# A change to a kernel

A Trainium2 kernel in Tile for eight cores. Each change is traced through the code before it is run; then its result is given, and at the end why.

## The inputs

From the reference program:

~~~python
D_MODEL = 2048
BATCH = 1
SEQ = 256
DEPTH = 1
CHUNK = 64
RET_WIDTH = D_MODEL // 2
ATT_WIDTH = D_MODEL - RET_WIDTH
RET_HEADS = 8
ATT_HEADS = 8
RET_HEAD_DIM = RET_WIDTH // RET_HEADS
ATT_HEAD_DIM = ATT_WIDTH // ATT_HEADS
MIX_WIDTH = RET_WIDTH + ATT_WIDTH
IN_WIDTH = 4 * RET_WIDTH + 3 * ATT_WIDTH
LEFT_CHUNKS = 8
BAND = (LEFT_CHUNKS + 1) * CHUNK
REL_CLIP = 128
REL_SIZE = (CHUNK - 1) + REL_CLIP + 1
D_FF = 4 * D_MODEL
ROPE_BASE = 10000.0
EPS = 1e-6
GN_EPS = 1e-5
kernel_name = "hymba_retention_chunkattn_sqrelu_block"
_drawn_inputs = setup_float32
def setup_float32(seed: int = 0) -> dict:
    key = jax.random.key(0)
    ks = jax.random.split(key, 12)
    f32 = jnp.float32
    nrm = lambda k, shape, scale: jax.random.normal(k, shape, f32) * scale
    return {
        "x": jax.random.normal(ks[0], (BATCH, SEQ, D_MODEL), f32),
        "norm1_g": 1.0 + nrm(ks[1], (DEPTH, D_MODEL), 0.05),
        "w_in": nrm(ks[2], (DEPTH, D_MODEL, IN_WIDTH), D_MODEL ** -0.5),
        "ret_norm_g": 1.0 + nrm(ks[3], (DEPTH, RET_WIDTH), 0.05),
        "q_norm_g": 1.0 + nrm(ks[4], (DEPTH, ATT_HEAD_DIM), 0.05),
        "k_norm_g": 1.0 + nrm(ks[5], (DEPTH, ATT_HEAD_DIM), 0.05),
        "rel_bias": nrm(ks[6], (DEPTH, ATT_HEADS, REL_SIZE), 0.2),
        "w_out": nrm(ks[7], (DEPTH, MIX_WIDTH, D_MODEL), MIX_WIDTH ** -0.5),
        "norm2_g": 1.0 + nrm(ks[8], (DEPTH, D_MODEL), 0.05),
        "w_ff1": nrm(ks[9], (DEPTH, D_MODEL, D_FF), D_MODEL ** -0.5),
        "w_ff2": nrm(ks[10], (DEPTH, D_FF, D_MODEL), D_FF ** -0.5),
    }
def setup_float32(seed=0):
    import zlib
    import numpy as np
    out = dict(_drawn_inputs(seed))
    spreads = {}
    factors = {'ret_norm_g': 2.876, 'q_norm_g': 8.0, 'k_norm_g': 8.0, 'rel_bias': 3.01}
    for name, (base, spread) in spreads.items():
        noise = np.random.default_rng([zlib.crc32(name.encode()), seed]).standard_normal(out[name].shape)
        drawn = base * np.exp(spread * noise) if base else spread * noise
        out[name] = __import__('jax').numpy.asarray(drawn.astype(out[name].dtype))
    for name, factor in factors.items():
        out[name] = (out[name] * factor).astype(out[name].dtype)
    return out
def setup_inputs():
    return {k: jnp.asarray(v).astype(jnp.bfloat16) for k, v in setup_float32(0).items()}
~~~

## The kernel

This version passes the check below.

~~~python
import numpy as np
import ml_dtypes
import concourse.bass as bass
from concourse import mybir
BF = mybir.dt.bfloat16
F32 = mybir.dt.float32
ALU = mybir.AluOpType
ACTF = mybir.ActivationFunctionType
AX = mybir.AxisListType
NPBF = ml_dtypes.bfloat16
RANKS = ("core_a", "core_b", "hbm")
def input_shard_spec():
    return {
        "w_out": (None, None, RANKS),
        "w_ff1": (None, None, RANKS),
        "w_ff2": (None, None, RANKS),
        "norm2_g": (None, RANKS),
    }
def _tables():
    half = 64
    inv = 10000.0 ** (-np.arange(half, dtype=np.float64) / half)
    ang = inv[:, None] * np.arange(256)[None, :]
    cs = np.zeros((128, 2, 256), np.float32)
    cs[:64, 0] = np.cos(ang)
    cs[64:, 0] = np.cos(ang)
    cs[:64, 1] = np.sin(ang)
    cs[64:, 1] = -np.sin(ang)
    dec = np.zeros((4, 128, 2, 384), np.float32)
    pos = np.arange(256)
    ok = (pos[None, :] // 64) >= (pos[:, None] // 64)
    for h in range(8):
        lg = np.log1p(-np.exp2(-(5.0 + h)))
        m = np.exp(lg * np.abs(pos[:, None] - pos[None, :])) * ok * 128.0 ** -0.5
        dec[h // 2, :, h % 2, :256] = m[:128, :]
        dec[h // 2, :, h % 2, 256:] = m[128:, 128:]
    eye = np.eye(128, dtype=np.float32)
    mats = np.stack([eye, eye[::-1]], axis=1)
    row = np.zeros((1, 2, 128), np.float32)
    row[0, 0, :64] = 1.0
    row[0, 1, 64:] = -1e30
    return cs, dec, mats, row
def kernel(tc, ins, outs):
    nc = tc.nc
    G = [list(range(8))]
    cs_np, dec_np, mats_np, row_np = _tables()
    cs_d = nc.inline_tensor(cs_np.astype(NPBF), "rope_tab")
    dec_d = nc.inline_tensor(dec_np.astype(NPBF), "decay_tab")
    mats_d = nc.inline_tensor(mats_np.astype(NPBF), "mats_tab")
    row_d = nc.inline_tensor(row_np.astype(NPBF), "row_tab")
    r_d = nc.dram_tensor("rel_ext", [2, 384], BF, kind="Internal")
    x, out = ins["x"][0], outs[0][0]
    w_in = ins["w_in"][0]
    win_v = w_in.rearrange("(k p) (s h c) -> p k s h c", p=128, s=7, h=4)
    w1_v = ins["w_ff1"][0].rearrange("(k p) c -> p k c", p=128)
    w2_v = ins["w_ff2"][0].rearrange("(r i p) c -> p i r c", p=128, i=8)
    wo_v = ins["w_out"][0].rearrange("(k p) c -> p k c", p=128)
    with (
        tc.sbuf_pool(name="sb", bufs=1) as sb,
        tc.psum_pool(name="ps", bufs=1) as pp,
    ):
        def after(dma, op):
            tc.add_manual_dep(dma.ins, op.ins.name, mybir.DependencyInfo(mybir.DependencyClass.Sync, mybir.DependencyReason.DATA), reason="dma turn")
        def st(shape, dt, name):
            return sb.tile(shape, dt, name=name, tag=name)
        arm_tags = [0]
        def at(shape, dt, name):
            arm_tags[0] += 1
            return sb.tile(shape, dt, name=name, tag=f"arm{arm_tags[0]}")
        def acc(i, name):
            return pp.tile([128, 2, 256], F32, name=name, tag=f"A{i}")
        def misc(name, dt=F32, n=512):
            return pp.tile([128, n], dt, name=name, tag="B", bufs=3)
        xs = st([128, 2, 2048], BF, "xs")
        wih = [sb.tile([128, 8, 4, 256], BF, name=f"wi{i}", tag=f"big{i}") for i in range(2)]
        def wi(kt, s):
            return wih[kt // 8][:, kt % 8, s]
        wo = st([128, 16, 256], BF, "wo")
        w1 = st([128, 16, 1024], BF, "w1")
        x_v = x.rearrange("(b p) c -> p b c", p=128)
        def load_x(eng, c):
            eng.dma_start(out=xs[:, :, c * 512:(c + 1) * 512], in_=x_v[:, :, c * 512:(c + 1) * 512])
        with tc.manual_schedule(engines={mybir.EngineType.PE, mybir.EngineType.SP, mybir.EngineType.DVE, mybir.EngineType.Activation}):
            mats = st([128, 2, 128], BF, "mats")
            g1row = st([16, 128], BF, "g1row")
            load_x(nc.scalar, 0)
            nc.scalar.dma_start(out=mats[:], in_=mats_d[:])
            nc.scalar.dma_start(out=g1row[:], in_=ins["norm1_g"][0].rearrange("(k p) -> k p", p=128))
            nc.scalar.preload_act_table_set("natural_log_exp_and_others")
            idle = st([128, 512], BF, "idle")
            nc.vector.memset(idle[:], 1.0)
            pid = nc.partition_id()
            hp = nc.s_assert_within(pid >> 1, 0, 3, skip_runtime_bounds_check_because="pid is in range(8)")
            ident, flip = mats[:, 0], mats[:, 1]
            grow = st([6, 128], BF, "grow")
            rel = st([2, 192], BF, "rel")
            nc.gpsimd.dma_start(out=rel[:], in_=ins["rel_bias"][0].rearrange("(h j) r -> h j r", j=2)[bass.ds(hp, 1)].rearrange("o j r -> (o j) r"))
            nc.gpsimd.dma_start(out=grow[4:6], in_=ins["ret_norm_g"][0].rearrange("(h j p) -> h j p", p=128, j=2)[bass.ds(hp, 1)].rearrange("o j p -> (o j) p"))
            nc.gpsimd.dma_start(out=grow[0:1], in_=ins["q_norm_g"][:])
            nc.gpsimd.dma_start(out=grow[1:2], in_=ins["k_norm_g"][:])
            nc.gpsimd.dma_start(out=grow[2:4], in_=ins["norm2_g"][0].rearrange("(b p) -> b p", p=128))
            def spin(n, name):
                junk_ps = misc(name)
                for _ in range(n):
                    nc.tensor.matmul(junk_ps[:], idle[:, 0:128], idle[:], start=True, stop=True)
            ones = st([128, 128], BF, "ones")
            nc.vector.memset(ones[:], 1.0 / 128.0)
            ones_f = st([128, 128], F32, "ones_f")
            nc.vector.memset(ones_f[:], 1.0)
            eps = st([128, 2], F32, "eps")
            nc.vector.memset(eps[:, 0:1], 1e-5)
            nc.vector.memset(eps[:, 1:2], 1e-6)
            onecol = st([128, 1], BF, "onecol")
            nc.vector.memset(onecol[:], 1.0)
            g1f = st([128, 16], F32, "g1f")
            def gain1():
                g1_ps = pp.tile([128, 16], BF, name="g1_ps", tag="B", bufs=3)
                nc.tensor.transpose(g1_ps[:], g1row[:], mats[0:16, 0, 0:16])
                nc.vector.tensor_copy(g1f[:], g1_ps[:])
            gf = st([128, 7], F32, "gf")
            def gains():
                g_ps = pp.tile([128, 6], BF, name="g_ps", tag="B", bufs=3)
                nc.tensor.transpose(g_ps[:], grow[:], mats[0:6, 0, 0:6])
                nc.vector.tensor_copy(gf[:, 0:6], g_ps[:])
                nc.vector.scalar_tensor_tensor(gf[:, 6:7], gf[:, 0:1], 128.0 ** -0.5, gf[:, 1:2], ALU.mult, ALU.mult)
            rext = st([2, 384], BF, "rext")
            nc.gpsimd.tensor_copy(rext[:, 0:128], rel[:, 191:192].to_broadcast([2, 128]))
            nc.gpsimd.tensor_copy(rext[:, 128:319], rel[:, 190::-1])
            nc.gpsimd.tensor_copy(rext[:, 319:384], rel[:, 0:1].to_broadcast([2, 65]))
            nc.gpsimd.dma_start(out=r_d[:], in_=rext[:])
            r_ap = r_d[:]
            xT = st([128, 16, 256], BF, "xT")
            junk = st([128, 2, 512], BF, "junk")
            ss4 = st([128, 2, 4], F32, "ss4")
            rstd = st([128, 2], F32, "rstd")
            var_x = st([128, 2], F32, "var_x")
            rb = st([128, 256], F32, "rb")
            mix = st([128, 2, 256], BF, "mix")
            xo = st([128, 2, 256], BF, "xo")
            def flip_x(c):
                for k2 in range(2):
                    tp = pp.tile([128, 2, 256], BF, name=f"tp{c}{k2}", tag="B", bufs=3)
                    for j in range(2):
                        kt = 4 * c + 2 * k2 + j
                        for b in range(2):
                            nc.tensor.transpose(tp[:, j, b * 128:(b + 1) * 128], xs[:, b, kt * 128:(kt + 1) * 128], ident)
                    for j in range(2):
                        kt = 4 * c + 2 * k2 + j
                        if j == 0 or c == 0:
                            nc.vector.tensor_scalar(xT[:, kt], tp[:, j], g1f[:, kt:kt + 1], None, ALU.mult)
                        else:
                            nc.scalar.mul(xT[:, kt], tp[:, j], g1f[:, kt:kt + 1])
            def squares(c):
                for b in range(2):
                    nc.scalar.activation(junk[:, b], xs[:, b, c * 512:(c + 1) * 512], ACTF.Square, accum_out=ss4[:, b, c:c + 1])
            def row_scale():
                nc.vector.reduce_sum(var_x[:], ss4[:], axis=AX.X)
                nc.vector.tensor_scalar(var_x[:], var_x[:], 1.0 / 2048, 1e-6, ALU.mult, ALU.add)
                nc.scalar.activation(rstd[:], var_x[:], ACTF.Ln)
                nc.scalar.activation(rstd[:], rstd[:], ACTF.Exp, scale=-0.5)
            def row_scale_all(dg):
                for b in range(2):
                    nc.vector.tensor_scalar(dg[:, b], ident, rstd[:, b:b + 1], None, ALU.mult)
                rb_ps = misc("rb_ps", n=256)
                for b in range(2):
                    nc.tensor.matmul(rb_ps[:, b * 128:(b + 1) * 128], ones_f[:], dg[:, b], start=True, stop=True)
                nc.scalar.copy(rb[:], rb_ps[:])
            def load_chunk(first_seg, nseg, c):
                for kt in (2 * c, 2 * c + 1):
                    nc.sync.dma_start(out=wih[0][:, kt, 0:nseg], in_=win_v[:, kt, first_seg:first_seg + nseg, bass.ds(hp, 1), :].rearrange("p s o c -> p (s o) c"))
            def load_seg(first_seg, s):
                nc.sync.dma_start(out=wih[1][:, :, s], in_=win_v[:, 8:16, first_seg + s, bass.ds(hp, 1)].rearrange("p k o c -> p k (o c)"))
            def load_head(first_seg, nseg):
                load_chunk(first_seg, nseg, 0)
                load_x(nc.sync, 1)
                load_chunk(first_seg, nseg, 1)
                load_x(nc.sync, 2)
                load_chunk(first_seg, nseg, 2)
                load_x(nc.sync, 3)
                load_chunk(first_seg, nseg, 3)
            def proj_t(ps, s, kts):
                for kt in kts:
                    for j in range(2):
                        nc.tensor.matmul(ps[:, j], wi(kt, s)[:, j * 128:(j + 1) * 128], xT[:, kt], start=(kt == 0 and j == 0), stop=(kt == 15 and j == 1))
            def proj_h(ps, s, kts, j):
                for kt in kts:
                    nc.tensor.matmul(ps[:], wi(kt, s)[:, j * 128:(j + 1) * 128], xT[:, kt], start=(kt == 0), stop=(kt == 15))
            def proj_v(ps, s, kts):
                for kt in kts:
                    for b in range(2):
                        nc.tensor.matmul(ps[:, b], xT[:, kt, b * 128:(b + 1) * 128], wi(kt, s), start=(kt == 0 and b == 0), stop=(kt == 15 and b == 1))
            def front(segs):
                spin(3, "spin0")
                gain1()
                turns = {0: (0,), 3: (1,), 6: (2,), 7: (3,)}
                for kt in range(8):
                    for c in turns.get(kt, ()):
                        if c:
                            squares(c)
                        flip_x(c)
                        if c == 0:
                            squares(c)
                    for f, ps, s in segs:
                        f(ps, s, [kt])
                gains()
                row_scale()
            HI = range(8, 16)
            flat = lambda t: t[:].rearrange("p h t -> p (h t)")
            with tc.If((pid & 1) == 0) as cmp:
                load_head(0, 4)
                cs = at([128, 2, 256], BF, "cs")
                dec = at([128, 2, 384], BF, "dec")
                load_seg(0, 1)
                nc.sync.dma_start(out=cs[:], in_=cs_d[:])
                load_seg(0, 0)
                load_seg(0, 2)
                nc.sync.dma_start(out=dec[:], in_=dec_d[bass.ds(hp, 1)].rearrange("o p h f -> p (o h) f"))
                load_seg(0, 3)
                psq, psk, psv = acc(0, "rq"), acc(1, "rk"), acc(2, "rv")
                psg = [pp.tile([128, 256], F32, name=f"rg{h}", tag=f"A{3 + h}") for h in range(2)]
                front([(proj_t, psk, 1), (proj_t, psq, 0), (proj_v, psv, 2), *((lambda ps, s, kts, h=h: proj_h(ps, s, kts, h), psg[h], 3) for h in range(2))])
                proj_t(psk, 1, HI)
                row_scale_all(at([128, 2, 128], F32, "rdg"))
                ct = at([128, 256], BF, "ct")
                sn = at([128, 256], BF, "sn")
                nc.gpsimd.tensor_tensor(ct[:], cs[:, 0], rb[:], ALU.mult)
                nc.gpsimd.tensor_tensor(sn[:], cs[:, 1], rb[:], ALU.mult)
                def rope(ps, nm):
                    raw = at([128, 2, 256], BF, nm + "w")
                    u = at([128, 2, 256], BF, nm + "u")
                    v = at([128, 2, 256], BF, nm + "v")
                    o = at([128, 2, 256], BF, nm + "o")
                    nc.scalar.copy(raw[:], ps[:])
                    nc.vector.tensor_tensor(u[:], raw[:], ct[:].unsqueeze(1).to_broadcast([128, 2, 256]), ALU.mult)
                    nc.vector.tensor_tensor(v[0:64], raw[64:128], sn[64:128].unsqueeze(1).to_broadcast([64, 2, 256]), ALU.mult)
                    nc.vector.tensor_tensor(v[64:128], raw[0:64], sn[0:64].unsqueeze(1).to_broadcast([64, 2, 256]), ALU.mult)
                    nc.vector.tensor_tensor(o[:], u[:], v[:], ALU.add)
                    return o
                kT = rope(psk, "rk_")
                proj_t(psq, 0, HI)
                qT = rope(psq, "rq_")
                proj_v(psv, 2, HI)
                vw = at([128, 2, 256], BF, "vw")
                vs = at([128, 4], F32, "vs")
                vT = at([128, 2, 256], BF, "vT")
                def blk(b, h):
                    return (slice(None), b, slice(h * 128, (h + 1) * 128))
                def center_v(h, eng=nc.vector):
                    for b in range(2):
                        nc.scalar.activation(vw[blk(b, h)], psv[blk(b, h)], ACTF.Copy, scale=rstd[:, b:b + 1], accum_out=vs[:, 2 * h + b:2 * h + b + 1])
                    eng.tensor_scalar(vs[:, 2 * h:2 * h + 2], vs[:, 2 * h:2 * h + 2], 1.0 / 128, None, ALU.mult)
                    for b in range(2):
                        eng.tensor_scalar(vT[blk(b, h)], vw[blk(b, h)], vs[:, 2 * h + b:2 * h + b + 1], None, ALU.subtract)
                sp, sm, y, ysq, var = [], [], [], [], []
                rs = at([128, 2, 256], F32, "rrs")
                gz = at([128, 2, 256], F32, "gz")
                gc = at([128, 2, 256], F32, "gc")
                t = at([128, 2, 256], F32, "rt")
                def mask(h):
                    sm.append(at([128, 384], BF, f"rsm{h}"))
                    nc.vector.tensor_tensor(sm[h][:], sp[h][:], dec[:, h], ALU.mult)
                def values(h):
                    y.append(pp.tile([128, 256], F32, name=f"ry{h}", tag=f"A{h}"))
                    nc.tensor.matmul(y[h][:], vT[:, 0, h * 128:(h + 1) * 128], sm[h][:, 0:256], start=True, stop=False)
                    nc.tensor.matmul(y[h][:, 128:256], vT[:, 1, h * 128:(h + 1) * 128], sm[h][:, 256:384], start=False, stop=True)
                    ysq.append(at([128, 256], BF, f"rysq{h}"))
                    nc.scalar.square(ysq[h][:], y[h][:])
                def variance(h):
                    var.append(misc(f"rvar{h}", n=256))
                    nc.tensor.matmul(var[h][:], ones[:], ysq[h][:], start=True, stop=True)
                    nc.scalar.activation(rs[:, h], var[h][:], ACTF.Ln, bias=eps[:, 0:1])
                def gate(h):
                    nc.vector.tensor_tensor(gz[:, h], psg[h][:], rb[:], ALU.mult)
                    nc.vector.tensor_scalar(gc[:, h], gz[:, h], -43.0, None, ALU.max)
                    nc.scalar.activation(gc[:, h], gc[:, h], ACTF.Exp, scale=-1.0)
                    nc.scalar.activation(gc[:, h], gc[:, h], ACTF.Ln, bias=1.0)
                def merge(h):
                    nc.vector.scalar_tensor_tensor(t[:, h], rs[:, h], 0.5, gc[:, h], ALU.mult, ALU.add)
                    nc.scalar.activation(t[:, h], t[:, h], ACTF.Exp, scale=-1.0)
                    nc.vector.scalar_tensor_tensor(gz[:, h], gz[:, h], gf[:, 4 + h:5 + h], y[h][:], ALU.mult, ALU.mult)
                def finish(h):
                    nc.vector.tensor_tensor(mix[:, h], gz[:, h], t[:, h], ALU.mult)
                proj_h(psg[0], 3, range(8, 14), 0)
                for h in range(2):
                    s_ps = misc(f"rs{h}", n=384)
                    nc.tensor.matmul(s_ps[:, 0:256], kT[:, h, 0:128], qT[:, h, :], start=True, stop=True)
                    nc.tensor.matmul(s_ps[:, 256:384], kT[:, h, 128:256], qT[:, h, 128:256], start=True, stop=True)
                    sp.append(s_ps)
                center_v(0)
                mask(0)
                proj_h(psg[0], 3, range(14, 16), 0)
                center_v(1, nc.gpsimd)
                gate(0)
                mask(1)
                proj_h(psg[1], 3, range(8, 11), 1)
                values(0)
                proj_h(psg[1], 3, range(11, 13), 1)
                variance(0)
                proj_h(psg[1], 3, range(13, 14), 1)
                values(1)
                merge(0)
                proj_h(psg[1], 3, range(14, 16), 1)
                gate(1)
                finish(0)
                variance(1)
                spin(16, "spin2")
                merge(1)
                finish(1)
            with cmp.Else():
                arm_tags[0] = 0
                load_head(4, 3)
                row = at([1, 2, 128], BF, "row")
                han = at([128, 2, 256], BF, "han")
                load_seg(4, 1)
                nc.sync.dma_start(out=row[:], in_=row_d[:])
                load_seg(4, 0)
                nc.sync.dma_start(out=han[:], in_=bass.AP(r_ap.tensor, 0, [[1, 128], [384, 2], [1, 256]]))
                load_seg(4, 2)
                psq, psk, psv = acc(0, "aq"), acc(1, "ak"), acc(2, "av")
                front([(proj_t, psk, 1), (proj_t, psq, 0), (proj_v, psv, 2)])
                dg = at([128, 2, 128], BF, "adg")
                for b in range(2):
                    nc.vector.tensor_scalar(dg[:, b], ident, var_x[:, b:b + 1], 128e-6, ALU.mult, ALU.mult)
                proj_t(psk, 1, HI)
                def sumsq(ps, nm):
                    zq = at([128, 2, 256], BF, nm + "zq")
                    for h in range(2):
                        nc.scalar.square(zq[:, h], ps[:, h])
                    return zq
                def qknorm(ps, zq, nm, gain):
                    ms = misc(nm + "ms")
                    for h in range(2):
                        nc.tensor.matmul(ms[:, h * 256:(h + 1) * 256], ones[:], zq[:, h], start=(h == 0), stop=False)
                        for b in range(2):
                            c0 = h * 256 + b * 128
                            nc.tensor.matmul(ms[:, c0:c0 + 128], ones[:], dg[:, b], start=False, stop=(h == 1 and b == 1))
                    rs = at([128, 2, 256], F32, nm + "rs")
                    o = at([128, 2, 256], BF, nm + "o")
                    for h in range(2):
                        nc.scalar.activation(rs[:, h], ms[:, h * 256:(h + 1) * 256], ACTF.Ln)
                        nc.scalar.activation(rs[:, h], rs[:, h], ACTF.Exp, scale=-0.5)
                        if gain is None:
                            nc.vector.tensor_tensor(o[:, h], ps[:, h], rs[:, h], ALU.mult)
                        else:
                            nc.vector.scalar_tensor_tensor(o[:, h], ps[:, h], gain, rs[:, h], ALU.mult, ALU.mult)
                    return o
                kz = sumsq(psk, "ak_")
                proj_t(psq, 0, range(8, 12))
                kT = qknorm(psk, kz, "ak_", None)
                proj_t(psq, 0, range(12, 16))
                qz = sumsq(psq, "aq_")
                QB = ((0, 128), (128, 384))
                sps = [misc(f"as{h}", n=384) for h in range(2)]
                for h in range(2):
                    nc.tensor.matmul(sps[h][:, 0:128], flip, han[:, h, 128:256], start=True, stop=False)
                    nc.tensor.matmul(sps[h][:, 128:384], flip, han[:, h, :], start=False, stop=False)
                    for n1 in (128, 384):
                        nc.tensor.matmul(sps[h][:, n1 - 128:n1], row[:, 0], row[:, 1], start=False, stop=False)
                proj_v(psv, 2, range(8, 10))
                qT = qknorm(psq, qz, "aq_", gf[:, 6:7])
                proj_v(psv, 2, range(10, 16))
                for h in range(2):
                    for b, (n0, n1) in enumerate(QB):
                        nc.tensor.matmul(sps[h][:, n0:n1], qT[:, h, b * 128:(b + 1) * 128], kT[:, h, 0:n1 - n0], start=False, stop=(b == 1))
                spin(4, "spin5")
                nm = at([128, 2, 2], F32, "anm")
                sm = at([128, 2, 2], F32, "asm")
                p = at([128, 2, 384], BF, "ap")
                ri = at([128, 2, 2], F32, "ari")
                di = at([128, 2, 2, 128], BF, "adi")
                for h in range(2):
                    for b, (n0, n1) in reversed(list(enumerate(QB))):
                        nc.vector.tensor_reduce(nm[:, h, b:b + 1], sps[h][:, n0:n1], AX.X, ALU.max, negate=True)
                        nc.scalar.activation(p[:, h, n0:n1], sps[h][:, n0:n1], ACTF.Exp, bias=nm[:, h, b:b + 1], accum_out=sm[:, h, b:b + 1])
                vA = at([128, 2, 256], BF, "vA")
                for b in range(2):
                    nc.scalar.mul(vA[:, b], psv[:, b], rstd[:, b:b + 1])
                pts = []
                for h in range(2):
                    nc.vector.reciprocal(ri[:, h], sm[:, h])
                    for b in range(2):
                        nc.vector.tensor_scalar(di[:, h, b], ident, ri[:, h, b:b + 1], None, ALU.mult)
                    pt_ps = pp.tile([128, 384], F32, name=f"apt{h}", tag=f"A{3 + h}")
                    nc.tensor.matmul(pt_ps[:, 0:128], p[:, h, 0:128], di[:, h, 0], start=True, stop=True)
                    nc.tensor.matmul(pt_ps[:, 128:256], p[:, h, 128:256], di[:, h, 1], start=True, stop=True)
                    nc.tensor.matmul(pt_ps[:, 256:384], p[:, h, 256:384], di[:, h, 1], start=True, stop=True)
                    pts.append(pt_ps)
                for h in range(2):
                    pt = at([128, 384], BF, f"aptS{h}")
                    if h == 0:
                        nc.scalar.copy(pt[:], pts[h][:])
                    else:
                        nc.vector.tensor_copy(pt[:], pts[h][:])
                    y = pp.tile([128, 256], F32, name=f"ay{h}", tag=f"A{h}")
                    nc.tensor.matmul(y[:], vA[:, 0, h * 128:(h + 1) * 128], pt[:, 0:256], start=True, stop=False)
                    nc.tensor.matmul(y[:, 128:256], vA[:, 1, h * 128:(h + 1) * 128], pt[:, 256:384], start=False, stop=True)
                    nc.scalar.copy(mix[:, h], y[:])
                spin(10, "spin3")
            nc.sync.dma_start(out=xo[:], in_=x.rearrange("(b p) (r c) -> p b r c", p=128, r=8)[:, :, bass.ds(pid, 1)].rearrange("p b o c -> p b (o c)"))
            for c in range(2):
                nc.sync.dma_start(out=wo[:, 8 * c:8 * c + 8], in_=wo_v[:, 8 * c:8 * c + 8])
            w1_e = w1[:].rearrange("p (r b) c -> p b r c", b=2)
            w1_ve = w1_v.rearrange("p (r b) c -> p b r c", b=2)
            w2h = [sb.tile([128, 4, 8, 256], BF, name=f"w2{i}", tag=f"big{i}") for i in range(2)]
            def load_w1(n):
                b, c = divmod(n, 4)
                return nc.sync.dma_start(out=w1_e[:, b, 2 * c:2 * c + 2], in_=w1_ve[:, b, 2 * c:2 * c + 2])
            def load_w2(i):
                return nc.sync.dma_start(out=w2h[i // 4][:, i % 4], in_=w2_v[:, i])
            for n in range(4):
                load_w1(n)
            mixall = [st([128, 8, 256], BF, f"mixall{j}") for j in range(2)]
            hall = [st([128, 8, 256], BF, f"hall{j}") for j in range(2)]
            ssall = st([128, 8, 2], F32, "ssall")
            hid = [st([128, 8, 512], BF, f"hid{i}") for i in range(4)]
            fin = [st([128, 8, 256], BF, f"fin{b}") for b in range(2)]
            shared = [t[:] for t in (*mixall, *hall, ssall, *hid, *fin)]
            AG = "R p f -> S p R f"
            with tc.collective(replica_groups=G, shared_outs=shared, sems=11) as cc:
                sems = list(cc.sems)
                def gather(dst, src):
                    s = sems.pop(0)
                    inc = cc.remote_dma_broadcast_einops(dst[:], src, remote_sem=s, repeat=AG)
                    cc.wait_inc(s, inc, acquire=[dst[:]])
                for j in range(2):
                    gather(mixall[j], mix[:, j])
                    if j == 0:
                        turn = cc.last_trigger
                    else:
                        after(load_w1(4), turn)
                        load_w1(5)
                hT = st([128, 2, 256], BF, "hT")
                x1T = st([128, 2, 256], BF, "x1T")
                sqT = st([128, 2, 256], BF, "sqT")
                pso = [misc(f"pso{b}", n=256) for b in range(2)]
                for cb in range(2):
                    for b in range(2):
                        nc.tensor.matmul(pso[cb][:, b * 128:(b + 1) * 128], xo[:, b, cb * 128:(cb + 1) * 128], ident, start=(b == 0), stop=False)
                def out_part(j, cb):
                    for r in range(8):
                        kt = r + j if r % 2 == 0 else 8 + r - 1 + j
                        nc.tensor.matmul(pso[cb][:], wo[:, kt, cb * 128:(cb + 1) * 128], mixall[j][:, r], start=False, stop=(j == 1 and r == 7))
                out_part(0, 0)
                out_part(0, 1)
                for cb in range(2):
                    out_part(1, cb)
                    if cb == 1:
                        spin(6, "spin4")
                    op = nc.scalar.mul(hT[:, cb], pso[cb][:], gf[:, 2 + cb:3 + cb])
                    gather(hall[cb], hT[:, cb])
                    if cb == 1:
                        after(load_w1(6), op)
                        load_w1(7)
                        for i in range(6):
                            load_w2(i)
                    nc.vector.tensor_copy(x1T[:, cb], pso[cb][:])
                    nc.scalar.square(sqT[:, cb], pso[cb][:])
                pf = [acc(i, f"ff{i}") for i in range(4)]
                aT = st([128, 4, 2, 256], BF, "aT")
                def own_x1():
                    ssp = misc("ssp", n=2)
                    for b in range(2):
                        for cb in range(2):
                            nc.tensor.matmul(ssp[:, b:b + 1], sqT[:, cb, b * 128:(b + 1) * 128], onecol[:], start=(cb == 0), stop=(cb == 1))
                    ssl = st([128, 2], F32, "ssl")
                    nc.vector.tensor_copy(ssl[:], ssp[:])
                    gather(ssall, ssl[:])
                    xt_ps = pp.tile([128, 2, 256], BF, name="xt_ps", tag="B", bufs=3)
                    for b in range(2):
                        for cb in range(2):
                            nc.tensor.transpose(xt_ps[:, b, cb * 128:(cb + 1) * 128], x1T[:, cb, b * 128:(b + 1) * 128], ident)
                    x1 = st([128, 2, 256], BF, "x1")
                    nc.vector.tensor_copy(x1[:], xt_ps[:])
                    return x1
                x1 = None
                for r in range(8):
                    if r == 4:
                        x1 = own_x1()
                    for i in range(8):
                        nc.tensor.matmul(pf[i // 2][:, i % 2], w1[:, 2 * r, i * 128:(i + 1) * 128], hall[0][:, r], start=(r == 0 and i % 2 == 0), stop=False)
                for n in range(4):
                    for r in range(8):
                        for i in range(2):
                            c0 = (2 * n + i) * 128
                            nc.tensor.matmul(pf[n][:, i], w1[:, 2 * r + 1, c0:c0 + 128], hall[1][:, r], start=False, stop=(r == 7 and i == 1))
                    rl = sb.tile([128, 2, 256], F32, name=f"rl{n}", tag="rl", bufs=2)
                    for i in range(2):
                        nc.scalar.activation(rl[:, i], pf[n][:, i], ACTF.Relu)
                        op = nc.vector.tensor_tensor(aT[:, n, i], rl[:, i], rl[:, i], ALU.mult)
                    gather(hid[n], aT[:, n].rearrange("p i t -> p (i t)"))
                    if n == 3:
                        after(load_w2(6), op)
                        load_w2(7)
                r2 = st([128, 2], F32, "r2")
                nc.vector.reduce_sum(r2[:], ssall[:].rearrange("p r b -> p b r"), axis=AX.X)
                nc.vector.tensor_scalar(r2[:], r2[:], 1.0 / 2048, 1e-6, ALU.mult, ALU.add)
                nc.vector.reciprocal(r2[:], r2[:])
                py = [misc(f"py{b}", n=256) for b in range(2)]
                yo = st([128, 2, 256], BF, "yo")
                out_v = out.rearrange("(b p) (r c) -> b p r c", p=128, r=8)
                for b, i0, i1 in ((0, 0, 6), (1, 0, 4), (0, 6, 8), (1, 4, 8)):
                    for i in range(i0, i1):
                        for r in range(8):
                            nc.tensor.matmul(py[b][:], hid[i // 2][:, r, (i % 2) * 256 + b * 128:(i % 2) * 256 + (b + 1) * 128], w2h[i // 4][:, i % 4, r], start=(i == 0 and r == 0), stop=(i == 7 and r == 7))
                    if i1 == 8:
                        nc.vector.scalar_tensor_tensor(yo[:, b], py[b][:], r2[:, b:b + 1], x1[:, b], ALU.mult, ALU.add)
                        gather(fin[b], yo[:, b])
                        nc.sync.dma_start(out=out_v[b], in_=fin[b][:])
~~~

## The check

Each version is built for the chip and then run in the instruction-level simulator with its race detector on. The run must end, and the outputs must be finite and agree with the reference within bounds. A version can fail by a data race, a semaphore race, a deadlock, NaN or inf, wrong values, a read of memory that it has not written, or a refusal by the build. The simulator fills memory that was never written with NaN and refuses most reads of bytes that still belong to an earlier tile. Tile gives a tile its slot at its first write; tiles of one tag take their slots in the order in which the code first writes them, while other ready work may be reordered; a deadlock over slots is found when the kernel is built. The race detector takes semaphore waits and drains, with what follows from them, as order. Queue order serves between TensorE's matmuls and transposes, except in the row-tile case below; on another engine it does not order a compute instruction's write after an earlier compute instruction's read, whatever the distance. It also counts as data races, when nothing orders them, two engines on one PSUM bank and 32-partition quadrant, reads included; two matmuls from different row tiles of one tiling mode into one bank and quadrant; and two Pool instructions in which different Q7 cores both read or both write the same 16 partitions, the cores being counted from each operand's start partition. A wait on an engine's compute instruction covers its earlier compute instructions. Most reads of SBUF or PSUM bytes last written under another tensor's name are refused, padding included.

## Change 1, to the kernel above

~~~diff
--- before.py
+++ after.py
@@ -262,21 +262,25 @@
                     y.append(pp.tile([128, 256], F32, name=f"ry{h}", tag=f"A{h}"))
                     nc.tensor.matmul(y[h][:], vT[:, 0, h * 128:(h + 1) * 128], sm[h][:, 0:256], start=True, stop=False)
                     nc.tensor.matmul(y[h][:, 128:256], vT[:, 1, h * 128:(h + 1) * 128], sm[h][:, 256:384], start=False, stop=True)
+                def square(h):
                     ysq.append(at([128, 256], BF, f"rysq{h}"))
                     nc.scalar.square(ysq[h][:], y[h][:])
                 def variance(h):
                     var.append(misc(f"rvar{h}", n=256))
                     nc.tensor.matmul(var[h][:], ones[:], ysq[h][:], start=True, stop=True)
+                def log_var(h):
                     nc.scalar.activation(rs[:, h], var[h][:], ACTF.Ln, bias=eps[:, 0:1])
                 def gate(h):
                     nc.vector.tensor_tensor(gz[:, h], psg[h][:], rb[:], ALU.mult)
                     nc.vector.tensor_scalar(gc[:, h], gz[:, h], -43.0, None, ALU.max)
+                def gate_exp(h):
                     nc.scalar.activation(gc[:, h], gc[:, h], ACTF.Exp, scale=-1.0)
+                def gate_log(h):
                     nc.scalar.activation(gc[:, h], gc[:, h], ACTF.Ln, bias=1.0)
                 def merge(h):
                     nc.vector.scalar_tensor_tensor(t[:, h], rs[:, h], 0.5, gc[:, h], ALU.mult, ALU.add)
+                    nc.vector.scalar_tensor_tensor(gz[:, h], gz[:, h], gf[:, 4 + h:5 + h], y[h][:], ALU.mult, ALU.mult)
                     nc.scalar.activation(t[:, h], t[:, h], ACTF.Exp, scale=-1.0)
-                    nc.vector.scalar_tensor_tensor(gz[:, h], gz[:, h], gf[:, 4 + h:5 + h], y[h][:], ALU.mult, ALU.mult)
                 def finish(h):
                     nc.vector.tensor_tensor(mix[:, h], gz[:, h], t[:, h], ALU.mult)
                 proj_h(psg[0], 3, range(8, 14), 0)
@@ -291,18 +295,24 @@
                 center_v(1, nc.gpsimd)
                 gate(0)
                 mask(1)
-                proj_h(psg[1], 3, range(8, 11), 1)
+                proj_h(psg[1], 3, range(8, 12), 1)
                 values(0)
-                proj_h(psg[1], 3, range(11, 13), 1)
+                proj_h(psg[1], 3, range(12, 16), 1)
+                values(1)
+                gate(1)
+                gate_exp(0)
+                square(0)
                 variance(0)
-                proj_h(psg[1], 3, range(13, 14), 1)
-                values(1)
+                gate_log(0)
+                log_var(0)
+                square(1)
+                variance(1)
+                spin(13, "spin2")
+                gate_exp(1)
                 merge(0)
-                proj_h(psg[1], 3, range(14, 16), 1)
-                gate(1)
+                gate_log(1)
+                log_var(1)
                 finish(0)
-                variance(1)
-                spin(16, "spin2")
                 merge(1)
                 finish(1)
             with cmp.Else():
@@ -386,16 +396,13 @@
                     pts.append(pt_ps)
                 for h in range(2):
                     pt = at([128, 384], BF, f"aptS{h}")
-                    if h == 0:
-                        nc.scalar.copy(pt[:], pts[h][:])
-                    else:
-                        nc.vector.tensor_copy(pt[:], pts[h][:])
+                    nc.scalar.copy(pt[:], pts[h][:])
                     y = pp.tile([128, 256], F32, name=f"ay{h}", tag=f"A{h}")
                     nc.tensor.matmul(y[:], vA[:, 0, h * 128:(h + 1) * 128], pt[:, 0:256], start=True, stop=False)
                     nc.tensor.matmul(y[:, 128:256], vA[:, 1, h * 128:(h + 1) * 128], pt[:, 256:384], start=False, stop=True)
-                    nc.scalar.copy(mix[:, h], y[:])
+                    nc.vector.tensor_copy(mix[:, h], y[:])
                 spin(10, "spin3")
-            nc.sync.dma_start(out=xo[:], in_=x.rearrange("(b p) (r c) -> p b r c", p=128, r=8)[:, :, bass.ds(pid, 1)].rearrange("p b o c -> p b (o c)"))
+            nc.gpsimd.tensor_copy(xo[:], xs[:].rearrange("p b (r c) -> p b r c", r=8)[:, :, bass.ds(pid, 1)].rearrange("p b o c -> p b (o c)"))
             for c in range(2):
                 nc.sync.dma_start(out=wo[:, 8 * c:8 * c + 8], in_=wo_v[:, 8 * c:8 * c + 8])
             w1_e = w1[:].rearrange("p (r b) c -> p b r c", b=2)
@@ -406,7 +413,7 @@
                 return nc.sync.dma_start(out=w1_e[:, b, 2 * c:2 * c + 2], in_=w1_ve[:, b, 2 * c:2 * c + 2])
             def load_w2(i):
                 return nc.sync.dma_start(out=w2h[i // 4][:, i % 4], in_=w2_v[:, i])
-            for n in range(4):
+            for n in range(3):
                 load_w1(n)
             mixall = [st([128, 8, 256], BF, f"mixall{j}") for j in range(2)]
             hall = [st([128, 8, 256], BF, f"hall{j}") for j in range(2)]
@@ -426,8 +433,8 @@
                     if j == 0:
                         turn = cc.last_trigger
                     else:
-                        after(load_w1(4), turn)
-                        load_w1(5)
+                        after(load_w1(3), turn)
+                        load_w1(4)
                 hT = st([128, 2, 256], BF, "hT")
                 x1T = st([128, 2, 256], BF, "x1T")
                 sqT = st([128, 2, 256], BF, "sqT")
@@ -448,9 +455,10 @@
                     op = nc.scalar.mul(hT[:, cb], pso[cb][:], gf[:, 2 + cb:3 + cb])
                     gather(hall[cb], hT[:, cb])
                     if cb == 1:
-                        after(load_w1(6), op)
+                        after(load_w1(5), op)
+                        load_w1(6)
                         load_w1(7)
-                        for i in range(6):
+                        for i in range(4):
                             load_w2(i)
                     nc.vector.tensor_copy(x1T[:, cb], pso[cb][:])
                     nc.scalar.square(sqT[:, cb], pso[cb][:])
@@ -487,9 +495,9 @@
                         nc.scalar.activation(rl[:, i], pf[n][:, i], ACTF.Relu)
                         op = nc.vector.tensor_tensor(aT[:, n, i], rl[:, i], rl[:, i], ALU.mult)
                     gather(hid[n], aT[:, n].rearrange("p i t -> p (i t)"))
-                    if n == 3:
-                        after(load_w2(6), op)
-                        load_w2(7)
+                    if n >= 2:
+                        after(load_w2(2 * n), op)
+                        load_w2(2 * n + 1)
                 r2 = st([128, 2], F32, "r2")
                 nc.vector.reduce_sum(r2[:], ssall[:].rearrange("p r b -> p b r"), axis=AX.X)
                 nc.vector.tensor_scalar(r2[:], r2[:], 1.0 / 2048, 1e-6, ALU.mult, ALU.add)
@@ -497,7 +505,7 @@
                 py = [misc(f"py{b}", n=256) for b in range(2)]
                 yo = st([128, 2, 256], BF, "yo")
                 out_v = out.rearrange("(b p) (r c) -> b p r c", p=128, r=8)
-                for b, i0, i1 in ((0, 0, 6), (1, 0, 4), (0, 6, 8), (1, 4, 8)):
+                for b, i0, i1 in ((0, 0, 4), (1, 0, 4), (0, 4, 6), (1, 4, 6), (0, 6, 8), (1, 6, 8)):
                     for i in range(i0, i1):
                         for r in range(8):
                             nc.tensor.matmul(py[b][:], hid[i // 2][:, r, (i % 2) * 256 + b * 128:(i % 2) * 256 + (b + 1) * 128], w2h[i // 4][:, i % 4, r], start=(i == 0 and r == 0), stop=(i == 7 and r == 7))
~~~

### Trace

1. The hunks in order.
   - Retention helpers: `values`, `variance` and `gate` lose their ScalarE lines to the new `square`, `log_var`, `gate_exp` and `gate_log`. In `merge` the `gz` product moves ahead of the Exp.
   - Retention calls: `proj_h(psg[1], ...)` becomes ranges 8–12 and 12–16, the helpers are resequenced, and `spin2` falls from 16 to 13.
   - Attention tail: both `pt` copies go to ScalarE, and `mix[:, h]` is written by VectorE.
   - `xo`: the DMA from `x` becomes a `nc.gpsimd.tensor_copy` from `xs` at `bass.ds(pid, 1)`.
   - `load_w1`: 3 loads before the collective instead of 4, later indices shifted.
   - `load_w2`: 0–3 after the second hall gather, 4–7 after FF groups 2 and 3.
   - Final loop: six segments over `py` instead of four.

2. Tags of the retention arm. `at` numbers its tags by call, so a moved call could shift shapes against the other arm. The order was `rsm0`, `rsm1`, `rysq0`, `rysq1`. Now `mask(0)`, `mask(1)`, `square(0)` and `square(1)` make the same four calls in the same order, after `rrs`, `gz`, `gc`, `rt`. Every arm number keeps its shape, and SBUF does not grow.

3. Does tag "B" (3 slots) still turn over? From the scores on, first writes run `rs0`, `rs1`, `rvar0`, `rvar1`, `spin2`, as before. Call the slots a, b, c: `rvar0` takes c, `rvar1` can take a from `rs0`, and `spin2` can take b from `rs1`. The last readers are `mask(0)` and `mask(1)`, early in the VectorE order and not waiting on either variance. `pso0` and `pso1` then need two of the three: b is free after `spin2`, c is freed by `log_var(0)` and a by `log_var(1)`. Neither reader waits on `pso`. No slot cycle appears.

4. Can the fixed per-engine orders lock?
   - PE: proj 8–11, `values(0)`, proj 12–15, `values(1)`, `variance(0)`, `variance(1)`, spin.
   - ScalarE after `center_v`: `gate_exp(0)`, `square(0)`, `gate_log(0)`, `log_var(0)`, `square(1)`, `gate_exp(1)`, merge Exp 0, `gate_log(1)`, `log_var(1)`, merge Exp 1.
   - VectorE: `mask(0)`, `gate(0)`, `mask(1)`, `gate(1)`, two merge products, `finish(0)`, two more, `finish(1)`.

   `gate_exp(0)` needs `gate(0)`, which needs `psg[0]` after `range(14, 16)`, earlier on PE. `values(1)` needs `sm[1]` and the GpSimd-centred `vT`; both precede it. `variance(0)` needs `square(0)`, which needs `values(0)`. `square(1)` follows `log_var(0)`, which needs `variance(0)`; nothing before `variance(0)` on PE needs `square(1)`. Merge Exp 0 needs the first `t` product, which needs `gate_log(0)` and `log_var(0)`, both earlier on ScalarE. `finish(0)` waits on that Exp. `log_var(1)` needs `variance(1)`. Every edge points to something already placed.

5. Are the values right after the split? Row h of `gc` is clamped by `gate(h)`, then exponentiated, then logged; `t` is formed only after `gate_log` and `log_var`. For h=0 these come before `merge(0)`; for h=1 before `merge(1)`. `gz` is read by `gate`'s clamp before `merge` overwrites it, both on VectorE with dependencies from Tile. Swapping the Exp with the `gz` product touches disjoint tiles, `t` and `gz`. The clamp at -43 keeps Exp(43) finite in fp32.

6. PSUM banks. Could ScalarE `square(0)` and VectorE `merge(0)` read bank A0 together? The Trainium skill's PSUM page says that read pairs on one bank and quadrant collide too. The `gz` product follows the `t` product on VectorE, and `t` waits on `log_var(0)`, which waits through `variance(0)` on `ysq[0]`, so the square has completed. The same chain holds A1 for h=1. `gate(1)` reads A4, whose last matmul is kt=15; Tile waits for it. `values(1)` writes A1, a different bank.

7. Attention tail. ScalarE copies `pts[0]` from A3 and `pts[1]` from A4; PE forms y in A0, then A1; VectorE reads each into SBUF bf16 `mix`. VectorE may read PSUM. VectorE's earlier `di` work does not wait on y, and ScalarE has no later y copy in the arm. `mix` is fully written for both h before `gather(mixall[j], mix[:, j])`.

8. New GpSimd operand. Both `xs` and `xo` are SBUF, bf16, partition start 0, so the engine's PSUM ban is not touched. Source: `xs[p, b, c]` is x row b·128+p; with r=8, c=256 the slice at pid gives columns 256·pid to 256·pid+255, shape [128, 2, 256], as the removed DMA took from `x`. For pid=7 it ends at 2047, inside the row. A later step stays inside the partition's row: the b step is 2048 elements of a 4096-element row.

9. Are those bytes written under `xs`? Column blocks 0–3 are loaded by `load_x(nc.scalar, 0)` and by `load_head`, which both arms call with 1, 2, 3. `xs` has its own tag and nothing overwrites it. Every block has been consumed inside the arm by `flip_x(c)`. The copy stands after the If, which is scheduled as one unit, and Tile tracks the write to `xs` as for any reader. The register value is already usable on this engine: `hp`, derived from `pid`, addresses GpSimd DMAs. `pid` itself had sliced an 8-long axis in the removed line. The operands of every Pool compute instruction here start at partition 0, so no two different Q7 cores meet on the same 16 partitions.

10. Weight loads. w1 issues 0, 1, 2, then 3 after `turn`, 4, then 5 after `op`, 6, 7: all eight, before the FF loop reads them. Even blocks are n 0–3 and odd ones 4–7. w2 issues 0–3, then `2 * n` = 4, 5 at n=2 and 6, 7 at n=3: all eight, before the `py` loop.

11. Can the SP queue stall in a circle? `load_w1(3)` waits on the trigger of the first mix gather, which needs `mix`. `load_w1(5)` waits on the hT multiply, which needs `wo` (issued earlier), `mixall` and `xo` from GpSimd. `load_w2(4)` waits on `aT[:, 2]`, needing w1 and both hall tiles; all w1 loads precede it. `load_w2(6)` waits on n=3 likewise. `w2h[1]` now first writes big1 later, after `wih[1]` has no readers left.

12. Final loop. b=0 covers 0–3, 4–5, 6–7; b=1 the same. Start occurs at i=0, r=0 and stop at i=7, r=7, once per bank; `py0` and `py1` hold separate slots, so interleaving does not clear the other's bits. `i1 == 8` fires once for each b, in order 0, 1, so the semaphore count stays 2+2+1+4+2 = 11.

13. Nothing found fails. The riskiest new access is the register-offset GpSimd read of `xs` after the branch, closed by `load_head` writing blocks 1–3 in both arms and by Tile's tracking of `xs`. A refusal of that operand is the residual doubt. The forecast is a pass.

Verdict before the run: it passes the check (chance of passing: 86 in 100).

### Result

The version passed the check.

## Why change 1 passed

A near version read memory that it had not written, or went out of bounds:

~~~text
concourse.bass_interp.WorkerFailure: Worker process crashed during simulation: 3 (exit code 1), 4 (exit code 1), 5 (exit code 1), 6 (exit code 1), 7 (exit code 1), 8 (exit code 1)
Worker 3 raised RuntimeError: Attempt to read data for sbuf tensor xs_100 (id: 6) accessed memory that's uninitialized
(The other workers' errors are in this exception's `raised`, and on stderr.)
~~~

From that version to this one:

~~~diff
--- before.py
+++ after.py
@@ -205,5 +205,4 @@
                 row_scale()
             HI = range(8, 16)
-            nc.gpsimd.tensor_copy(xo[:], xs[:].rearrange("p b (r c) -> p b r c", r=8)[:, :, bass.ds(pid, 1)].rearrange("p b o c -> p b (o c)"))
             flat = lambda t: t[:].rearrange("p h t -> p (h t)")
             with tc.If((pid & 1) == 0) as cmp:
@@ -404,4 +403,5 @@
                     nc.vector.tensor_copy(mix[:, h], y[:])
                 spin(10, "spin3")
+            nc.gpsimd.tensor_copy(xo[:], xs[:].rearrange("p b (r c) -> p b r c", r=8)[:, :, bass.ds(pid, 1)].rearrange("p b o c -> p b (o c)"))
             for c in range(2):
                 nc.sync.dma_start(out=wo[:, 8 * c:8 * c + 8], in_=wo_v[:, 8 * c:8 * c + 8])
~~~

The place most likely to break is the new `xo` copy, which reads `xs` by engine instead of fetching the columns from `x` in DRAM. Core `pid` reads columns 256·pid to 256·pid+255, so it depends on the `load_x` block that holds them. Before the If only `load_x(nc.scalar, 0)` is issued, which covers columns 0–511. Blocks 1, 2 and 3 come from `load_head`, called inside each arm.

The near version put the same `nc.gpsimd.tensor_copy(xo[:], ...)` after `HI = range(8, 16)` and before `with tc.If(...)`. The dependency that Tile itself draws for a read can only reach writes already traced, so the copy there was ordered after block 0 alone. The message fits: workers 3 to 8 crashed and worker 3 names `xs_100` as uninitialized. If workers are numbered from 1 (likely), they are cores 2 to 7, exactly those whose columns start at 512 or later; cores 0 and 1 read block 0.

In the passing version the copy stands after `spin(10, "spin3")`, outside both arms. Both call `load_head`, so every block has been written under `xs` whichever arm ran, and the If is scheduled as one unit that the copy cannot enter. The rule, that `xs` must be written before it is read, comes from the message and the code.

The trace in hindsight. Step 9 decided it: it names `load_head` in both arms as the writer of blocks 1–3 and places the copy after the If, which is the very difference from the near version. Step 8's column arithmetic gives the core-to-block map.

Step 12's "the semaphore count stays 2+2+1+4+2 = 11" is right: the gathers number 11, which equals `sems=11`. Step 11's "has no readers left" holds, since `wih[1]` is read only inside the arms. 

The residual doubt, a refusal of the register-offset GpSimd operand, is settled for the build and simulator by the pass; no chip run is shown.

To carry over. When a DMA from DRAM is replaced by an engine copy from an SBUF tile loaded in pieces, check for every core that the piece it reads is written before the copy in program order, on both arms if the loads sit inside a branch.
